# A change to a kernel

A Trainium2 kernel in raw Bass. Each change is traced through the code before it is run; then its result is given, and at the end why.

## The inputs

From the reference program:

~~~python
D_MODEL = 1024
BATCH = 1
SEQ = 512
DEPTH = 1
POOL_WIDTH = D_MODEL // 2
POOL_WINDOWS = (2, 4, 8, 16)
N_POOL_GROUPS = len(POOL_WINDOWS)
POOL_GROUP = POOL_WIDTH // N_POOL_GROUPS
N_HEADS = 8
HEAD_DIM = 64
ATTN_WIDTH = N_HEADS * HEAD_DIM
MOBA_BLOCK = 256
MOBA_TOPK = 3
Q_CHUNK = 32
D_FF = 4 * D_MODEL
N_BRANCHES = 2
IN_WIDTH = POOL_WIDTH + 3 * ATTN_WIDTH + N_BRANCHES * D_MODEL
EPS = 1e-6
NEG = -1e30
DEPTH_2 = 2
N_MIXERS = 2
N_DIFF_LAYERS = (DEPTH_2 + 1) // 2
N_SWA_LAYERS = DEPTH_2 // 2
DIFF_HEADS = 8
DIFF_HEAD_DIM = D_MODEL // DIFF_HEADS // 2
DIFF_Q_BLOCK = 128
SWA_Q_HEADS = 16
SWA_KV_HEADS = 4
SWA_GROUP = SWA_Q_HEADS // SWA_KV_HEADS
SWA_HEAD_DIM = D_MODEL // SWA_Q_HEADS
WINDOW = 128
SWA_BLOCK = WINDOW
ROPE_DIM = 64
ROPE_THETA = 10000.0
D_FF_2 = 2816
CONV_WIDTH = 3
PLE_DIM = 256
_drawn_inputs = setup_inputs
def setup_inputs(seed=0):
    out = dict(first_inputs(seed))
    for name, value in second_inputs(seed + 1).items():
        if name != "x":
            out[name + "_2"] = value
    return out
def setup_inputs(seed=0):
    import zlib
    import numpy as np
    out = dict(_drawn_inputs(seed))
    spreads = {}
    factors = {'norm_mix_pre': 3.202,
     'b_gate': 25.634,
     'pool_scale': 11.615,
     'norm_mix_post': 11.205,
     'norm_mlp_pre': 17.527,
     'norm_mlp_post': 13.638,
     'ple_norm_2': 52.101,
     'diff_lambda_2': 5.525,
     'diff_subln_2': 9.155,
     'swa_sinks_2': 29.904,
     'ffn_conv_b_2': 14.106,
     'attn_norm_2': 2.691,
     'ffn_norm_2': 5.331}
    for name, (base, spread) in spreads.items():
        noise = np.random.default_rng([zlib.crc32(name.encode()), seed]).standard_normal(out[name].shape)
        drawn = base * np.exp(spread * noise) if base else spread * noise
        out[name] = __import__('jax').numpy.asarray(drawn.astype(out[name].dtype))
    for name, factor in factors.items():
        out[name] = (out[name] * factor).astype(out[name].dtype)
    return out
~~~

## The kernel

This version passes the check below. Parts that the changes do not touch are left out, as marked.

~~~python
from contextlib import ExitStack
import numpy as np
import concourse.bass as bass
from concourse import mybir
F = mybir.dt.float32
R = mybir.dt.float32r
I32 = mybir.dt.int32
ACT = mybir.ActivationFunctionType
ALU = mybir.AluOpType
AX = mybir.AxisListType.X
S = 512
NC = 8
EPS = 1e-6
BIG = 3.0e38
NU = 6
LOOK = 4
NP = 3
# ... lines 18 to 20 left out
def vec_layout():
    at = 0
# ... lines 23 to 32 left out
        self.name, self.sem, self.n, self.at = name, None, 0, {}
    def mark(self, key, by=1):
        self.n += by
        self.at[key] = self.n
        return self.sem, by
# ... lines 38 to 40 left out
    def wait_ge(self, signal, key):
        value = 0 if isinstance(self.e, Count) else signal.at[key]
        if self.seen.get(signal.name, 0) < value:
            self.seen[signal.name] = value
            self.e.wait_ge(signal.sem, value)
class Count:
    def wait_ge(self, *a, **k):
        return self
    then_inc = dma_start = matmul = transpose = activation = tensor_tensor = tensor_scalar = wait_ge
    scalar_tensor_tensor = tensor_tensor_reduce = tensor_copy = stream_shuffle = reciprocal = wait_ge
    reduce_max = reduce_sum = memset = affine_select = wait_ge
class Pool:
    def __init__(self, views):
        self.views, self.free = dict(enumerate(views)), [(i, ()) for i in range(len(views))]
    def get(self):
        assert self.free, "no buffer is free"
        i, events = self.free.pop(0)
        return i, self.views[i], tuple(events)
    def release(self, i, *events):
        self.free.append((i, events))
    def lend(self, views, *events):
        for v in views:
            i = len(self.views)
            self.views[i] = v
            self.free.append((i, events))
    def take_back(self, first):
        gone = [x for x in self.free if x[0] >= first]
        self.free = [x for x in self.free if x[0] < first]
        assert len(gone) == len(self.views) - first
        for i, _ in gone:
            del self.views[i]
        return tuple(t for _, ts in gone for t in ts)
# ... lines 73 to 79 left out
        for run in (sync_program, gpsimd_program, scalar_program, tensor_program, vector_program):
# ... lines 81 to 89 left out
class Machine:
    def __init__(self, nc, ctx):
        def sb(name, shape, dt):
            return ctx.enter_context(nc.sbuf_tensor(name, shape, dt))
        self.ra = sb("ra", [128, 32, 2, S], R)
        self.h = sb("h", [128, NC, S], F)
        self.raw = sb("raw", [128, NP, 2, S], F)
        self.fa = sb("fa", [128, 8, S], F)
# ... lines 98 to 107 stand in the diff
        self.gbuf = sb("gbuf", [128, 4, S], F)
        self.cr = sb("cr", [128, S], F)[:, :]
        self.sr = sb("sr", [128, S], F)[:, :]
        self.banks = [ctx.enter_context(nc.psum_tensor(f"b{i}", [128, S], F)) for i in range(8)]
        self.lam = self.sm[:, 92:93]
        self.sink8 = self.sm[:, 76:92]
        self.subg = self.sm[:, 93:94]
        self.signals = {}
    def sig(self, name):
        return self.signals.setdefault(name, Signal(name))
    def hl(self, i):
        return self.ra[:, i, 0, :], self.ra[:, i, 1, :]
    def vc(self, name, i):
        return self.vec[:, V_COLS[name] + i:V_COLS[name] + i + 1]
# ... lines 122 to 131 left out
def sync_program(e, m, table):
    w = Lane(e)
    for n, (kind, a) in enumerate(table):
# ... lines 135 to 139 left out
        elif kind == "weights":
            slot, src, split_of_slot, landed = a
            if split_of_slot is not None:
                w.wait_ge(*split_of_slot)
            e.dma_start(m.raw[:, slot, :, :].rearrange("p a b -> p (a b)"), src).then_inc(*landed.mark(n, 16))
# ... lines 145 to 150 left out
def gpsimd_program(e, m, table):
    w = Lane(e)
    w_high, w_low, low, els = (m.sig(k) for k in ("w_high", "w_low_p", "low_p", "elem_p"))
    for n, (kind, a) in enumerate(table):
        if kind == "constants":
            e.memset(m.ident[:, :], 0.0).then_inc(*els.mark((n, 0)))
            e.memset(m.ones[:, :], 1.0).then_inc(*els.mark((n, 1)))
            w.wait_ge(els, (n, 0))
            e.affine_select(out=m.ident[:, :], in_=m.ident[:, :], compare_op=ALU.not_equal, fill=1.0, base=0,
                            pattern=[[-1, 128]], channel_multiplier=1).then_inc(*els.mark(n))
        elif kind == "split":
# ... lines 162 to 164 left out
            e.tensor_tensor(wl, src, wh.bitcast(F), ALU.subtract).then_inc(*w_low.mark(n))
        elif kind == "parts" and a[2] == "p":
# ... lines 167 to 169 left out
            w.wait_ge(m.sig("high"), n)
            e.tensor_tensor(dl, src, dh.bitcast(F), ALU.subtract).then_inc(*low.mark(n))
        elif kind == "square_add" and a[3] == "p":
            q, free, src, _, made, sum_ready = a
            w.wait_ge(m.sig("square"), n)
            w.wait_ge(*sum_ready)
            e.tensor_tensor(m.ssq[:, :], m.ssq[:, :], q, ALU.add).then_inc(*els.mark(n))
        elif kind == "rope" and a[6] == "p":
            sh, t1, sr = a[0], a[1], a[5]
            w.wait_ge(m.sig("rope_v"), (n, 0))
            w.wait_ge(*a[9])
            e.tensor_tensor(sh, sh, sr, ALU.mult).then_inc(*els.mark((n, 0)))
            w.wait_ge(m.sig("rope_v"), (n, 1))
            w.wait_ge(els, (n, 0))
            e.tensor_tensor(t1, t1, sh, ALU.add).then_inc(*els.mark(n))
        elif kind == "silu":
# ... lines 186 to 191 stand in the diff
    for n, (kind, a) in enumerate(table):
        if kind == "split":
            src, (wh, wl), landed, unit_used = a
            w.wait_ge(*landed)
            if unit_used is not None:
                w.wait_ge(*unit_used)
            e.activation(wh, src, ACT.Copy).then_inc(*w_high.mark(n))
        elif kind == "parts":
# ... lines 200 to 202 left out
            e.activation(dh, src, ACT.Copy).then_inc(*high.mark(n))
# ... lines 204 to 206 left out
        elif kind == "input_high":
# ... lines 208 to 210 left out
            e.activation(uh, src, ACT.Copy, scale=g).then_inc(*high.mark(n))
# ... lines 212 to 216 left out
        elif kind == "square_add":
            q, free, src, _, made, sum_ready = a
# ... lines 219 to 221 left out
        elif kind == "copy_rb":
# ... lines 223 to 226 left out
            e.activation(m.rb[:, :], m.banks[STB][:, :], ACT.Copy).then_inc(*act.mark(n))
# ... lines 228 to 230 left out
            e.activation(dst, r, ACT.Sin).then_inc(*act.mark(n))
        elif kind == "exp_diff":
            parts, nm, su, bias_done = a
            w.wait_ge(*bias_done)
            for c, (b, dst, free) in enumerate(parts):
                for t in free:
                    w.wait_ge(*t)
# ... lines 238 to 248 stand in the diff
            for t in free:
                w.wait_ge(*t)
            e.activation(dst, src, ACT.Copy).then_inc(*high.mark(n))
        elif kind == "out_high":
            oh, src, pv_done = a
            w.wait_ge(*pv_done)
            e.activation(oh, src, ACT.Copy).then_inc(*high.mark(n))
        elif kind == "gate":
            z, b, rb, bias, free, mm_done = a
            w.wait_ge(m.sig("evac"), n)
            e.activation(z, z, ACT.Sigmoid, bias=bias).then_inc(*act.mark(n))
        elif kind == "copy_out":
# ... lines 261 to 264 left out
            e.activation(dst, m.banks[b][:, :], ACT.Copy).then_inc(*act.mark(n))
        elif kind == "relu2":
            z, b, rb, free, mm_done = a
            w.wait_ge(m.sig("evac"), n)
            e.activation(z, z, ACT.Square).then_inc(*act.mark(n))
        elif kind == "lambda":
            z, landed = a
            w.wait_ge(m.sig("stat_v"), (n, 1))
            e.activation(z[:, 386:388], z[:, 384:386], ACT.Exp).then_inc(*act.mark(n))
# ... lines 274 to 279 left out
        elif kind == "conv_one":
# ... lines 281 to 284 left out
            e.activation(y, z, ACT.Identity, scale=mid, bias=cb).then_inc(*act.mark(n))
# ... lines 286 to 289 left out
        elif kind == "ple":
            j, b, z, y, rb, copied, free, h_done, mm_done = a
            w.wait_ge(m.sig("evac"), (n, 0))
            e.activation(z, z, ACT.Sigmoid).then_inc(*act.mark(n))
def tensor_program(e, m, table):
    w = Lane(e)
    mm, score, turned, pv, stat = (m.sig(k) for k in ("mm", "score", "turned", "pv", "stat_t"))
    for n, (kind, a) in enumerate(table):
        if kind == "mm":
# ... lines 299 to 305 left out
            for j, b in enumerate(bs):
                c = (q * len(bs) + j) * 128
                ps = m.banks[b][:, :]
                e.matmul(ps, wh[:, c:c + 128], xh, start=start, stop=False)
                e.matmul(ps, wh[:, c:c + 128], xl, start=False, stop=False)
                last = e.matmul(ps, wl[:, c:c + 128], xh, start=False, stop=stop)
                if stop or j == len(bs) - 1:
                    last.then_inc(*mm.mark((n, j)))
        elif kind == "hold" and a[0] == "pe":
# ... lines 315 to 324 stand in the diff
            e.matmul(ps, qh[rr, qs], kl[rr, ks], start=False, stop=True).then_inc(*score.mark(n))
        elif kind == "turn":
            b, src, blocks, free, made = a
            for t in free + made:
                w.wait_ge(*t)
            for q in range(blocks):
                x = e.transpose(m.banks[b][:, 128 * q:128 * q + 128], src[:, 128 * q:128 * q + 128], m.ident[:, :])
            x.then_inc(*turned.mark(n))
        elif kind == "pv":
# ... lines 334 to 345 left out
            x.then_inc(*pv.mark(n))
# ... lines 347 to 364 left out
        elif kind == "pool_mm":
# ... lines 366 to 368 left out
            ps = m.banks[b][:, :]
            e.matmul(ps, pwh[:, cs], gh, start=True, stop=False)
            e.matmul(ps, pwh[:, cs], gl, start=False, stop=False)
            e.matmul(ps, pwl[:, cs], gh, start=False, stop=True).then_inc(*mm.mark((n, 0)))
def vector_program(e, m, table):
    w = Lane(e)
    evac, low, soft, els, stat, rope = (m.sig(k) for k in ("evac", "low_v", "soft_v", "elem_v", "stat_v", "rope_v"))
    banks = m.banks
    for n, (kind, a) in enumerate(table):
# ... lines 378 to 393 left out
        elif kind == "square_add" and a[3] == "v":
            q, free, src, _, made, sum_ready = a
# ... lines 396 to 422 left out
        elif kind == "angles":
            ang, n1, nh, r, free, landed, shift, add = a
# ... lines 425 to 437 left out
            e.tensor_scalar(nh, n1, 2.0 ** -12, MAGIC, ALU.mult, ALU.add).then_inc(*rope.mark((n, 5)))
# ... lines 439 to 441 left out
            e.scalar_tensor_tensor(out=n1, in0=nh, scalar=-4096.0, in1=n1, op0=ALU.mult,
                                   op1=ALU.add).then_inc(*rope.mark((n, 7)))
            src, k = ang, 7
            for cc in (C1, C2, C3):
                w.wait_ge(rope, (n, k))
                e.scalar_tensor_tensor(out=r, in0=nh, scalar=-4096.0 * cc, in1=src, op0=ALU.mult,
                                       op1=ALU.add).then_inc(*rope.mark((n, k + 1)))
                w.wait_ge(rope, (n, k + 1))
                e.scalar_tensor_tensor(out=r, in0=n1, scalar=-cc, in1=r, op0=ALU.mult,
                                       op1=ALU.add).then_inc(*rope.mark((n, k + 2)))
                src, k = r, k + 2
            w.wait_ge(rope, (n, k))
            e.tensor_scalar(r, r, add, None, ALU.add).then_inc(*rope.mark((n, k + 1)))
            w.wait_ge(rope, (n, k + 1))
            e.tensor_scalar(r, r, 3.1415925, -3.1415925, ALU.min, ALU.max).then_inc(*rope.mark(n))
        elif kind == "sine":
            dst, r, reduced, which = a
            if which:
                w.wait_ge(m.sig("act"), n)
                e.tensor_scalar(dst, dst, m.vc("sgn", 0), None, ALU.mult).then_inc(*rope.mark(n))
        elif kind == "row_max":
            mx, b, score_done, free = a
            w.wait_ge(*score_done)
            for t in free:
                w.wait_ge(*t)
            e.reduce_max(mx, banks[b][:, :], AX).then_inc(*soft.mark(n))
        elif kind == "bias_diff":
            nm, mx, made = a
            w.wait_ge(*made)
            e.tensor_scalar(nm, mx, -0.125, None, ALU.mult).then_inc(*soft.mark(n))
        elif kind == "reciprocal":
            su, summed = a
            w.wait_ge(*summed)
            e.reciprocal(su, su).then_inc(*soft.mark(n))
        elif kind == "lambda_scale":
            su, made = a
            w.wait_ge(*made)
            e.tensor_scalar(su, su, m.lam, None, ALU.mult).then_inc(*soft.mark(n))
        elif kind == "combine":
            pa, pb, su, inverse, scaled = a
            w.wait_ge(*inverse)
            e.tensor_scalar(pa, pa, su[:, 0:1], None, ALU.mult).then_inc(*soft.mark((n, 0)))
            w.wait_ge(soft, (n, 0))
# ... lines 485 to 509 stand in the diff
            e.tensor_tensor(dl, src, dh.bitcast(F), ALU.subtract).then_inc(*low.mark(n))
        elif kind == "scaled_out":
            z, b, rb, free, mm_done = a
            w.wait_ge(*mm_done)
            w.wait_ge(*rb)
            for t in free:
                w.wait_ge(*t)
            e.tensor_tensor(z, banks[b][:, :], m.rb[:, :], ALU.mult).then_inc(*evac.mark(n))
# ... lines 518 to 525 left out
        elif kind == "rope":
# ... lines 527 to 530 left out
            e.stream_shuffle(sh, banks[b][:, :], SWAP).then_inc(*rope.mark((n, 0)))
# ... lines 532 to 534 left out
            e.tensor_tensor(t1, banks[b][:, :], cr, ALU.mult).then_inc(*rope.mark((n, 1)))
            if eng == "v":
# ... lines 537 to 539 left out
                e.tensor_tensor(t1, t1, sh, ALU.add).then_inc(*rope.mark(n))
        elif kind == "double":
# ... lines 542 to 545 left out
            e.tensor_tensor(dst[:, width:S], src[:, width:S], src[:, 0:S - width], ALU.add).then_inc(*els.mark((n, 0)))
            e.tensor_copy(dst[:, 0:width], src[:, 0:width]).then_inc(*els.mark(n))
        elif kind == "mean":
# ... lines 549 to 551 left out
            e.tensor_tensor(dst[:, 0:16], src[:, 0:16], m.vec[:, c:c + 16], ALU.mult).then_inc(*els.mark((n, 0)))
            w.wait_ge(els, (n, 0))
            e.tensor_tensor(dst[:, 0:16], dst[:, 0:16], x[:, 0:16], ALU.subtract).then_inc(*els.mark((n, 1)))
            e.scalar_tensor_tensor(out=dst[:, 16:S], in0=src[:, 16:S], scalar=1.0 / (2 << g), in1=x[:, 16:S],
                                   op0=ALU.mult, op1=ALU.subtract).then_inc(*els.mark(n))
# ... lines 557 to 562 left out
        elif kind == "gate":
            z, b, rb, bias, free, mm_done = a
# ... lines 565 to 683 left out
        self.last = {}
        build(self, m, A, out)
    def row(self, kind, *args):
        self.rows.append((kind, args))
        return len(self.rows) - 1
    def done(self, engine, name, key):
        self.last[engine] = (self.m.sig(name), key)
        return self.last[engine]
    def now(self, engine):
        return (self.last[engine],) if engine in self.last else ()
def build(sc, m, A, out):
    h, fa, sm, banks, vec, hl, vc = m.h, m.fa, m.sm, m.banks, m.vec, m.hl, m.vc
    row, done, now, plan = sc.row, sc.done, sc.now, sc.plan
# ... lines 697 to 702 left out
    bank_free = [()] * 8
# ... lines 704 to 710 left out
        slot = k % NP
        name, i = plan[k]
        sig = m.sig(f"raw{slot}")
# ... lines 714 to 716 left out
        slot = k % NP
# ... lines 718 to 740 left out
    def tick(n):
        bgn[0] += n
        if bgn[0] >= 9:
            bgn[0] = 0
            if bg:
                bg.pop(0)()
# ... lines 747 to 749 left out
    def linear(name, G, K, rhs, ntiles, evac, lb, first=0, hooks=None, order=None):
        kk = 4 // G
        base = first * K // 4
        step = 0
        for g in range(ntiles // G):
# ... lines 755 to 762 left out
            for ku in range(K // kk):
                u, parts, split_done = next_unit(name, order[ku] if order else base + g * (K // kk) + ku)
# ... lines 765 to 780 left out
    def run(gen):
        for _ in gen:
            pass
    clock = [0]
    def outputs(name, part, ready, evac, opens):
        def one(i):
            return linear(name, 2, 8, part, 2, evac, [2 * i, 2 * i + 1], first=2 * i,
                          order=[3 * i, 3 * i + 1, 3 * i + 2, 9 + i])
# ... lines 789 to 803 left out
    T = Pool([m.tmp[:, i, :] for i in range(NT)])
    T.lend([m.gbuf[:, i, :] for i in range(4)])
    def split(dst, src, made, eng="v", free=()):
# ... lines 807 to 813 left out
        bank_free[STB] = ((m.sig("stat_v"), (n, 0)),)
# ... lines 815 to 818 left out
        bank_free[STB] = None
        return done("pe", "stat_t", n)
    def add_square(src, made, eng="v"):
# ... lines 822 to 840 left out
        bank_free[STB] = (stat["rb"],)
    nin = [0]
    def load(dst, src, *before):
        sig = m.sig(f"in{nin[0]}")
        nin[0] += 1
        return (sig, row("load", sig, dst, src, before))
    h_tok = [(load(h[:, 0, :], A["x"][:, 0, :]),)]
    t_vec = load(vec[:, :], A["vec"])
    for i, (a, b) in enumerate(((1, 2), (2, 4), (4, 6), (6, 8))):
# ... lines 850 to 856 stand in the diff
    row("hold", "dve", (t_id,))
    row("hold", "act", (t_vec,))
    row("hold", "dve", (t_vec,))
    u_tok = [None] * NC
    def make_u(k, gain, free, eng="v"):
        uh, ul = U[k]
        g = vc(*gain)
# ... lines 864 to 871 left out
    made = [0]
# ... lines 873 to 893 left out
        def f():
            (i0, ang, f0), (i1, n1, f1), (i2, nh, f2), (i3, r, f3) = (T.get() for _ in range(4))
            t_pos = load(ang.bitcast(I32), A["pos"], *f0)
            n = row("angles", ang, n1, nh, r, (*f1, *f2, *f3), t_pos, shift, add)
            reduced = done("ve", "rope_v", n)
            dst = rope[:, which, :]
            def sine():
                n = row("sine", dst, r, reduced, which)
                v = done("ac", "act", n)
                if which:
                    v = done("ve", "rope_v", n)
                for i in (i0, i1, i2, i3):
                    T.release(i, v)
                t_rope.append(v)
            for _ in range(5):
                later(lambda: None)
            later(sine)
        return f
    sbk = [2, 3]
    tbk = [4, 5]
    obk = 6
    def rot(l):
        b = l.pop(0)
        l.append(b)
        return b
    def attention(kind, nun, spu, lat_t, lat_v, Q, KT, VT, span, O, gen, rate, PTb):
        acts = {}
        order = [0]
        PRI = (0.6, 3, 0.55, 0.7, 3.5)
        def at(slot, f, pri=1):
            order[0] += 1
            acts.setdefault(slot, []).append((pri, order[0], f))
        P = [[fa[:, 4 * b + i, :] for i in range(4)] for b in range(2)]
        p_free = {}
        pt = [[m.ra[:, PTb + 2 * p + z, :, :].rearrange("p a (b c) -> p (a b) c", b=2)
               for z in range(2)] for p in range(2)]
        pt_free = [(), ()]
        p_tok = {}
        small = {}
        def s_tile(t, i, comp=None):
            lo, hi = span(i)
            b = rot(sbk)
            qh, ql, rw, qt = Q(t)
            kh, kl, krow, kt_ = KT(t)
# ... lines 938 to 1007 stand in the diff
        def turn(t, i):
            k = (t % 2) * 4 + i
            lo, hi = span(i)
            nb = (hi - lo) // 128
            b = rot(tbk)
            a = P[t % 2][i]
            n = row("turn", b, a, nb, bank_free[b], (p_tok[(t, i)],))
            x = done("pe", "turned", n)
            p_free[k] = (x,)
            k0 = lo // 128
            h0 = 128 * (i % 2)
            dst = [pt[i // 2][z][:, k0:k0 + nb, h0:h0 + 128] for z in range(2)]
            src = banks[b][:, 0:128 * nb].rearrange("p (a b) -> p a b", b=128)
            free = pt_free[i // 2] if i % 2 == 0 else ()
            hi = done("ac", "high", row("turn_high", dst[0], src, x, free))
            bank_free[b] = None
            def low():
                lo = done("ve", "low_v", row("turn_low", dst[1], dst[0], src, hi))
                bank_free[b] = (lo,)
                small[(t, i)] = lo
            sched(1, low)
        def pv(t, pr):
            vh, vl, vt = VT(t)
            ready = (*vt, small[(t, 2 * pr)], small[(t, 2 * pr + 1)])
            if pr == 0:
                ready += tuple(bank_free[obk])
                bank_free[obk] = None
            parts = []
            for kt in range(4):
                qs = [i for i in (2 * pr, 2 * pr + 1) if span(i)[0] <= 128 * kt < span(i)[1]]
                if qs:
                    parts.append((-len(qs), kt, 128 * (qs[0] % 2), 128 * (qs[-1] % 2) + 128))
            parts.sort()
            last = done("pe", "pv", row("pv", (vh, vl), pt[pr], pr, parts, obk, ready))
            pt_free[pr] = (last,)
            if pr == 1:
                O(t, last, sched)
        slot_now = [0]
        def sched(d, f):
            at(slot_now[0] + d, f, 0)
        def start(slot, t, i):
            bias, expo, norm1, norm2, norm3 = soft(t, i)
# ... lines 1050 to 1061 left out
        live = True
        slot = 0
        while slot <= max(acts):
            slot_now[0] = clock[0] = slot
            for _ in range(rate(slot)):
                if live and next(gen, "end") == "end":
                    live = False
            if not live:
                tick(9)
            todo = acts.get(slot, [])
            while todo:
                todo.sort(key=lambda z: z[:2])
                todo.pop(0)[2]()
# ... lines 1075 to 1080 stand in the diff
        def turn_v():
            tb = rot(tbk)
            x = done("pe", "turned", row("turn", tb, z, 4, bank_free[tb], (v,)))
            T.release(i, x)
            vtoks[dst] = split(hl(dst), banks[tb][:, :], (x,))
            bank_free[tb] = vtoks[dst]
        return v, turn_v
    vtoks = {}
    def rope_tile(dst, b, tok, free, done_f, eng=None):
# ... lines 1090 to 1097 left out
        def parts():
            y = split(hl(dst), t1, (g,), eng="v" if first else "p", free=free())
            T.release(j, *y)
            done_f(y)
        later(lambda: None)
        later(parts)
        return ((m.sig("rope_v"), (n, 1)),)
    t_cr = [None]
    QK = X0
    VV = X0 + 4
    OO = X0 + 6
# ... lines 1109 to 1116 stand in the diff
            v = done("ve", "evac", row("scaled_q", z, b, vc("qs", j), stat["rb"], free, tok))
            def parts():
                y = split(hl(QK + (j % 2) * 2), z, (v,), eng="p", free=now("pe"))
                T.release(i, *y)
                qk_tok[("q", j)] = y
            later(parts)
            return (v,)
        return f
    def evac_k1(j):
        def f(_, b, tok):
            i, z, free = T.get()
            v = done("ve", "evac", row("scaled_out", z, b, stat["rb"], free, tok))
            def parts():
                y = split(hl(QK + (j % 2) * 2 + 1), z, (v,), eng="p", free=now("pe"))
                T.release(i, *y)
                qk_tok[("k", j)] = y
            later(parts)
            return (v,)
        return f
    def evac_v(dst, key):
        def f(_, b, tok):
            v, turn_v = v_tile(dst, b, tok)
            turns.append((turn_v, key))
            return (v,)
# ... lines 1141 to 1144 left out
    def evac_p(g, b, tok):
# ... lines 1146 to 1158 left out
        def parts():
# ... lines 1160 to 1167 left out
    def flush_turns():
        while turns:
            f, key = turns.pop(0)
# ... lines 1171 to 1190 left out
    def O1(t, pv_done, sched):
        j, r = t // 2, 64 * (t % 2)
        oh, ol = (z[r:r + 64, :] for z in hl(OO + j))
        src = banks[obk][r:r + 64, :]
        hi = done("ac", "high", row("out_high", oh, src, pv_done))
        def low():
            lo = done("ve", "low_v", row("out_low", ol, oh, src, hi))
            bank_free[obk] = (lo,)
            o_tok[j] = o_tok.get(j, ()) + (lo,)
        sched(1, low)
    def Q1(t):
        j = t // 2
        return (*hl(QK + (j % 2) * 2), 64 * (t % 2), qk_tok[("q", j)])
    def K1(t):
        j = t // 2
        return (*hl(QK + (j % 2) * 2 + 1), 64 * (t % 2), qk_tok[("k", j)])
    def V1(t):
        j = t // 2
        return (*hl(VV + j % 2), qk_tok[("v", j, VV + j % 2)])
    ahead = gen1()
    for _ in range(6):
        next(ahead)
    flush()
# ... lines 1214 to 1221 stand in the diff
    def pool_products():
        for g in range(4):
            b = rot(LB7)
            n = row("pool_mm", pw_parts, slice(128 * g, 128 * g + 128), hl(PY + g), b, (*bank_free[b], *pw_tok, *p_in[g]))
            t = done("pe", "mm", (n, 0))
            i, z, free = T.get()
            v = done("ve", "evac", row("pool_scale", z, b, g, t, free))
            bank_free[b] = (v,)
# ... lines 1230 to 1236 left out
        def f(j, b, tok):
            i, z, free = T.get()
            n = row("gate", z, b, stat["rb"], vc("b_gate", base + j), free, tok)
            v = done("ve", "evac", n)
            sg[(base, j)] = (i, z, done("ac", "act", n))
            return (v,)
# ... lines 1243 to 1301 left out
        def f(j, b, tok):
            q = j - 4 * blk
            i, z, free = T.get()
            n = row("relu2", z, b, stat["rb"], free, tok)
            v = done("ve", "evac", n)
            a_tok[(blk, q)] = split(hl(a_slot(blk, q)), z, (done("ac", "act", n),), free=a_free.get(blk - 2, ()))
            T.release(i, *a_tok[(blk, q)])
            return (v,)
        return f
    def evac_acc(first, last, then):
        def f(j, b, tok):
            dst = y_chunk(j)
            if first:
                y_tok[j] = done("ac", "act", row("copy_out", dst, b, tok, h_tok[j]))
            else:
                y_tok[j] = done("ve", "evac", row("accumulate", dst, b, tok, y_tok[j]))
            t = y_tok[j]
            if last:
                then(j)
            return (t,)
        return f
    def small_consts():
        i, z, free = T.get()
# ... lines 1325 to 1346 left out
    QK, VV, OO, PT2 = X0, X0 + 4, X0 + 6, X0 + 14
    o_tok2 = {}
    def resid(nxt, free):
        def f(j, b, tok):
            v = done("ve", "evac", row("residual", h[:, j, :], banks[b][:, :], (tok,), h_tok[j]))
            h_tok[j] = (v,)
            later(lambda: later_u(j, nxt, free))
            return (v,)
# ... lines 1355 to 1359 left out
        base = QK + (hd % 2) * 2
# ... lines 1361 to 1382 left out
    ahead = gen2()
    for _ in range(8):
# ... lines 1385 to 1389 left out
        bank_free[obk] = (z_t,)
# ... lines 1391 to 1415 left out
    def ffn2(l, nxt_gain):
        gv = {}
        def evac_conv(b, val, ntile):
            def f(j, bk, tok):
                ch = j + (FF2 if val else 0)
                left, mid, right = (vc("cw", (l * 3 + z) * 2 * FF2 + ch) for z in range(3))
                cb = vc("cb", l * 2 * FF2 + ch)
                i, z, f1 = T.get()
                q = (j - 4 * b)
                v = done("ve", "evac", row("scaled_out", z, bk, stat["rb"], f1, tok))
                d = {}
                def one():
                    if val:
                        d["i"], d["y"], f2 = T.get()
                    else:
                        d["y"], f2 = g_buf[q], g_free.get(q, ())
                    d["a"] = done("ac", "act", row("conv_one", d["y"], z, mid, cb, v, f2))
                def two():
                    n = row("conv_two", d["y"], z, left, right, d["a"], (g_buf[q], gv[(b, q)]) if val else None)
                    d["x"] = done("ve", "elem_v", n)
                    if val:
                        T.release(i, (m.sig("elem_v"), (n, 1)))
                        g_free[q] = (d["x"],)
                def three():
                    y = d["y"]
                    if val:
                        a_tok[(b, q)] = split(hl(a_slot(b, q)), y, (d["x"],), free=a_free.get(b - 2, ()))
                        T.release(d["i"], *a_tok[(b, q)])
                    else:
                        n = row("silu", z, y, d["x"])
                        done("ac", "act", n)
                        gv[(b, q)] = done("gp", "elem_p", n)
                        T.release(i, gv[(b, q)])
                tiles.append((one, two, three))
                if len(tiles) == ntile:
                    ts = list(tiles)
                    tiles.clear()
                    for s in range(ntile + 2):
                        later(lambda s=s: [ts[s - z][z]() for z in (2, 1, 0) if 0 <= s - z < ntile])
                return (v,)
# ... lines 1456 to 1470 left out
        NBK = 6
        for b in range(NBK + 1):
            if b < NBK:
                G = 4 if b < 5 else 2
                sfx = "" if G == 4 else "t"
                fst = 4 * b if G == 4 else 0
                off = 0 if G == 4 else 20
# ... lines 1478 to 1481 left out
            if b >= 1:
                K = 4 if b - 1 < 5 else 2
                rh = lambda k, b=b: (*hl(a_slot(b - 1, k)), a_tok[(b - 1, k)])
                last = b == NBK
# ... lines 1486 to 1519 left out
        if nxt_gain:
            U[:] = U_B
        run(linear(f"p_g{l}4", 4, 8, rhs_g, 4, evac_pg, LB7, hooks={1: spread_now}))
        run(linear(f"p_g{l}1", 1, 8, rhs_g, 4, lambda j, b, t: evac_pg(4 + j, b, t), LB7))
        flush()
        stat["rb_free"] = now("ve")
        back = T.take_back(NT)
# ... lines 1527 to 1534 stand in the diff
    row("hold", "dve", crsr_free)
    evac_first = [evac_v(VV + j, ("v", j, VV + j)) for j in range(2)]
    evac_first += [lambda _, b, t, j=j: rope_tile(KK + j, b, t, lambda: fr3, lambda y: k3.update({KK + j: y}),
                                                  ("p", "v")[j])
                   for j in range(2)]
    def proj_q(j):
        yield from linear("s_q", 1, 8, rhs_u, 1, lambda _, b, t: rope_tile(
            QK + j % 2, b, t, lambda: now("pe"), lambda y: qk_tok.update({("q3", j): y})),
            LB2, first=j, hooks={3: flush_turns})
    def gen3():
        for j in range(1, 8):
            yield from proj_q(j)
        ev_o[0] = resid(("ffn", 8), now("pe"))
        yield from outputs("s_o", lambda k: (*hl(OO + k), o_tok[k]), lambda k: len(o_tok.get(k, ())) == 2, ev_o[0],
                           (0, 64, 68))
    run(linear("s_first", 4, 8, rhs_u, 4, lambda j, b, t: evac_first[j](0, b, t), [0, 1, 2, 3],
               hooks={6: cols_now, 7: begin}))
    run(proj_q(0))
    ahead = gen3()
    for _ in range(7):
# ... lines 1555 to 1569 stand in the diff
    flush()
    ffn2(1, None)
    cols_now()
    t = spread(0, stat["root"])
    stored = m.sig("stored")
    for k in range(NC):
        v = done("ve", "elem_v", row("final", k, t, h_tok[k]))
        if k % 2:
# ... lines 1578 to 1580 left out
def lay(w, G):
    K, N = w.shape
# ... lines 1583 to 1591 left out
def half_interleave(w):
    K, N = w.shape
# ... lines 1594 to 1598 left out
def shape_constants():
# ... lines 1600 to 1604 left out
    qs = (2.0 ** (hd + 1 - 3)).astype(np.float32)
# ... lines 1606 to 1610 left out
    alibi = np.where(d >= 0, -d, np.float32(-BIG)).astype(np.float32)
    c = np.arange(384)[None, :] - 128
    band = np.where(np.abs(c - p[:, None]) <= 128, 0.0, -BIG).astype(np.float32)
    return invf, sgn, qs, icnt, alibi, band
def layout(i):
    i = {k: np.asarray(v) for k, v in i.items()}
    invf, sgn, qs, icnt, alibi, band = shape_constants()
# ... lines 1618 to 1677 left out
~~~

## The check

Each version is built for the chip and then run in the instruction-level simulator with its race detector on. The run must end, and the outputs must be finite and agree with the reference within bounds. A version can fail by a data race, a semaphore race, a deadlock, NaN or inf, wrong values, a read of memory that it has not written, or a refusal by the build. The simulator fills memory that was never written with NaN and refuses most reads of bytes that still belong to an earlier tile.

## Change 1, to the kernel above

~~~diff
--- before.py
+++ after.py
@@ -98,10 +98,10 @@
         self.tmp = sb("tmp", [128, NT, S], F)
         self.ssq = sb("ssq", [128, S], F)
         self.rb = sb("rb", [128, S], F)
-        self.mask = sb("mask", [128, S], F)
+        self.mask = sb("mask", [128, 642], F)
         self.rope = sb("rope", [128, 2, S], F)
         self.ident = sb("ident", [128, 128], F)
-        self.ones = sb("ones", [128, 128], F)
+        self.ones = sb("ones", [128, 2], F)
         self.vec = sb("vec", [128, NV], F)
         self.sm = sb("sm", [128, 96], F)
         self.smi = sb("smi", [128, 4], I32)
@@ -186,6 +186,10 @@
             z, y, conv = a
             w.wait_ge(m.sig("act"), n)
             e.tensor_tensor(y, y, z, ALU.mult).then_inc(*els.mark(n))
+        elif kind == "normalize" and a[2] == "p":
+            p, su, _, inverse = a
+            w.wait_ge(*inverse)
+            e.tensor_scalar(p, p, su, 1.0, ALU.mult, ALU.mult).then_inc(*els.mark(n))
 def scalar_program(e, m, table):
     w = Lane(e)
     w_high, high, square, act, soft = (m.sig(k) for k in ("w_high", "high", "square", "act", "soft_a"))
@@ -238,11 +242,9 @@
                 e.activation(dst, m.banks[b][:, :], ACT.Exp, bias=nm[:, c:c + 1], scale=0.125,
                              accum_out=su[:, c:c + 1]).then_inc(*soft.mark((n, c)))
         elif kind == "exp":
-            p, nm, sl, su, es, sink, bias_done = a
-            w.wait_ge(*bias_done)
-            e.activation(p, p, ACT.Exp, bias=nm, scale=sl, accum_out=su).then_inc(*soft.mark((n, 0)))
-            if es is not None:
-                e.activation(es, sink, ACT.Exp, bias=nm).then_inc(*soft.mark((n, 1)))
+            p, nm, su, min_done = a
+            w.wait_ge(*min_done)
+            e.activation(p, p, ACT.Exp, bias=nm, scale=-1.0, accum_out=su).then_inc(*soft.mark(n))
         elif kind == "turn_high":
             dst, src, turned, free = a
             w.wait_ge(*turned)
@@ -315,10 +317,10 @@
             for t in a[1]:
                 w.wait_ge(*t)
         elif kind == "score":
-            b, nk, (qh, ql), (kh, kl), row, i, lo, free, ready = a
+            b, c0, nk, (qh, ql), (kh, kl), row, i, lo, free, ready = a
             for t in free + ready:
                 w.wait_ge(*t)
-            ps = m.banks[b][:, 0:nk]
+            ps = m.banks[b][:, c0:c0 + nk]
             rr, qs, ks = slice(row, row + 64), slice(128 * i, 128 * i + 128), slice(lo, lo + nk)
             e.matmul(ps, qh[rr, qs], kh[rr, ks], start=True, stop=False)
             e.matmul(ps, ql[rr, qs], kh[rr, ks], start=False, stop=False)
@@ -485,25 +487,26 @@
             w.wait_ge(*scaled)
             e.scalar_tensor_tensor(out=pa, in0=pb, scalar=su[:, 1:2], in1=pa, op0=ALU.mult,
                                    op1=ALU.add).then_inc(*soft.mark(n))
-        elif kind == "mask_max":
-            p, b, nk, mk, mx, score_done, free = a
+        elif kind == "mask_min":
+            p, src, mk, sl, nm, score_done, free = a
             w.wait_ge(*score_done)
             for t in free:
                 w.wait_ge(*t)
-            e.tensor_tensor_reduce(p, banks[b][:, 0:nk], mk, 1.0, -BIG, ALU.add, ALU.max,
-                                   mx).then_inc(*soft.mark(n))
-        elif kind == "bias":
-            nm, mx, s8, sl, made = a
-            w.wait_ge(*made)
-            e.tensor_scalar(nm, mx, s8, -sl, ALU.max, ALU.mult).then_inc(*soft.mark(n))
-        elif kind == "add_sink":
-            su, es, made = a
-            w.wait_ge(*made)
-            e.tensor_tensor(su, su, es, ALU.add).then_inc(*soft.mark(n))
-        elif kind == "normalize":
-            p, su, inverse = a
+            e.tensor_tensor_reduce(p, src, mk, -sl, BIG, ALU.add, ALU.min, nm).then_inc(*soft.mark(n))
+        elif kind == "normalize" and a[2] == "v":
+            p, su, _, inverse = a
             w.wait_ge(*inverse)
             e.tensor_scalar(p, p, su, 1.0, ALU.mult, ALU.mult).then_inc(*soft.mark(n))
+        elif kind == "sink_column":
+            b, t, free = a
+            for f in free:
+                w.wait_ge(*f)
+            e.tensor_copy(banks[b][:, 384:385], m.sink8[:, t:t + 1]).then_inc(*soft.mark(n))
+        elif kind == "zero_columns":
+            for f in a[0]:
+                w.wait_ge(*f)
+            e.memset(m.mask[:, 384:385], 0.0).then_inc(*soft.mark((n, 0)))
+            e.memset(m.mask[:, 641:642], 0.0).then_inc(*soft.mark(n))
         elif kind in ("turn_low", "out_low"):
             dl, dh, src, rounded = a
             w.wait_ge(*rounded)
@@ -850,7 +853,7 @@
         if plan and i < NP:
             put_weights(i)
         h_tok += [(load(h[:, a:b, :], A["x"][:, a:b, :]),)] * (b - a)
-    t_cst = load(m.mask[:, :], A["alibi"])
+    t_cst = load(m.mask[:, 0:S], A["alibi"])
     n = row("constants")
     t_id = done("gp", "elem_p", n)
     row("hold", "pe", (t_id,))
@@ -938,70 +941,37 @@
             if comp is not None:
                 rw = krow = 64 * comp
             assert rw == krow
-            n = row("score", b, hi - lo, (qh, ql), (kh, kl), rw, i, lo, bank_free[b], (*qt, *kt_))
+            n = row("score", b, 0, hi - lo, (qh, ql), (kh, kl), rw, i, lo, bank_free[b], (*qt, *kt_))
             bank_free[b] = None
             return b, hi - lo, done("pe", "score", n)
         def soft(t, i):
             k = (t % 2) * 4 + i
             free2 = p_free.get((k, "s"), ())
             d = {}
-            if kind == "diff":
-                base = 24 + 8 * (k % 4)
-                a = P[t % 2][i]
-                ti, pb, tfree = T.get()
-                mx, nm, su = (sm[:, base + 2 * z:base + 2 * z + 2] for z in range(3))
-                parts = []
-                for comp in range(2):
-                    b, nk, ts = s_tile(t, i, comp)
-                    n = row("row_max", mx[:, comp:comp + 1], b, ts, free2)
-                    v = done("ve", "soft_v", n)
-                    parts.append((b, (a, pb)[comp], (p_free.get(k, ()), tfree)[comp]))
-                def bias():
-                    d["m"] = done("ve", "soft_v", row("bias_diff", nm, mx, v))
-                def expo():
-                    n = row("exp_diff", parts, nm, su, d["m"])
-                    d["x"] = done("ac", "soft_a", (n, 1))
-                    for c, (b, _, _) in enumerate(parts):
-                        bank_free[b] = ((m.sig("soft_a"), (n, c)),)
-                def norm1():
-                    d["r"] = done("ve", "soft_v", row("reciprocal", su, d["x"]))
-                def norm2():
-                    d["l"] = done("ve", "soft_v", row("lambda_scale", su[:, 1:2], d["r"]))
-                def norm3():
-                    v = done("ve", "soft_v", row("combine", a, pb, su, d["r"], d["l"]))
-                    T.release(ti, v)
-                    p_free[(k, "s")] = (v,)
-                    p_tok[(t, i)] = v
-                return bias, expo, norm1, norm2, norm3
-            base = 24 + 4 * k
-            mx, nm, su, es = (sm[:, base + z:base + z + 1] for z in range(4))
-            lo, hi = span(i)
-            a = P[t % 2][i][:, 0:hi - lo]
-            b, nk, ts = s_tile(t, i)
-            off = moff(i)
-            n = row("mask_max", a, b, nk, m.mask[:, off:off + nk], mx, ts, (*p_free.get(k, ()), *free2))
-            v = done("ve", "soft_v", n)
-            bank_free[b] = (v,)
-            if kind == "moba":
-                sl, s8 = 2.0 ** -(t + 1), -BIG
-            else:
-                sl, s8 = 0.125, m.sink8[:, t:t + 1]
+            base = 24 + 8 * (k % 4)
+            a = P[t % 2][i]
+            ti, pb, tfree = T.get()
+            mx, nm, su = (sm[:, base + 2 * z:base + 2 * z + 2] for z in range(3))
+            parts = []
+            for comp in range(2):
+                b, nk, ts = s_tile(t, i, comp)
+                n = row("row_max", mx[:, comp:comp + 1], b, ts, free2)
+                v = done("ve", "soft_v", n)
+                parts.append((b, (a, pb)[comp], (p_free.get(k, ()), tfree)[comp]))
             def bias():
-                d["m"] = done("ve", "soft_v", row("bias", nm, mx, s8, sl, v))
+                d["m"] = done("ve", "soft_v", row("bias_diff", nm, mx, v))
             def expo():
-                if kind == "moba":
-                    n = row("exp", a, nm, sl, su, None, None, d["m"])
-                    d["x"] = done("ac", "soft_a", (n, 0))
-                else:
-                    n = row("exp", a, nm, sl, su, es, vc("sinks", t), d["m"])
-                    d["x"] = done("ac", "soft_a", (n, 1))
+                n = row("exp_diff", parts, nm, su, d["m"])
+                d["x"] = done("ac", "soft_a", (n, 1))
+                for c, (b, _, _) in enumerate(parts):
+                    bank_free[b] = ((m.sig("soft_a"), (n, c)),)
             def norm1():
-                if kind != "moba":
-                    d["x"] = done("ve", "soft_v", row("add_sink", su, es, d["x"]))
+                d["r"] = done("ve", "soft_v", row("reciprocal", su, d["x"]))
             def norm2():
-                d["r"] = done("ve", "soft_v", row("reciprocal", su, d["x"]))
+                d["l"] = done("ve", "soft_v", row("lambda_scale", su[:, 1:2], d["r"]))
             def norm3():
-                v = done("ve", "soft_v", row("normalize", a, su, d["r"]))
+                v = done("ve", "soft_v", row("combine", a, pb, su, d["r"], d["l"]))
+                T.release(ti, v)
                 p_free[(k, "s")] = (v,)
                 p_tok[(t, i)] = v
             return bias, expo, norm1, norm2, norm3
@@ -1075,6 +1045,116 @@
             slot += 1
         run(gen)
         return (*now("pe"), *now("ve"), *now("ac"))
+    def attention_pairs(npairs, lat, lat_v, Q, KT, VT, span, c0, before_scores, mask_of, slope, O, gen, rate, PTb,
+                        norm):
+        acts = {}
+        order = [0]
+        def at(slot, f, pri=1):
+            order[0] += 1
+            acts.setdefault(slot, []).append((pri, order[0], f))
+        PB = Pool([fa[:, i, :] for i in range(8)])
+        pt = [[m.ra[:, PTb + 2 * p + z, :, :].rearrange("p a (b c) -> p (a b) c", b=2)
+               for z in range(2)] for p in range(2)]
+        pt_free = [(), ()]
+        tile = {}
+        small = {}
+        slot_now = [0]
+        def sched(d, f):
+            at(slot_now[0] + d, f, 0)
+        def scores(t, i):
+            lo, hi = span(i)
+            nk = hi - lo
+            k, p, free = PB.get()
+            nm, su = (sm[:, 24 + 4 * k + z:25 + 4 * k + z] for z in range(2))
+            b = rot(sbk)
+            qh, ql, rw, qt = Q(t)
+            kh, kl, krow, kt_ = KT(t)
+            assert rw == krow
+            if before_scores:
+                before_scores(t, i, b)
+            n = row("score", b, c0(i), nk, (qh, ql), (kh, kl), rw, i, lo, bank_free[b], (*qt, *kt_))
+            done("pe", "score", n)
+            mk, made = mask_of(t, i)
+            wide = mk.shape[-1]
+            n = row("mask_min", p[:, 0:wide], banks[b][:, c0(i):c0(i) + wide], mk, slope(t), nm, (m.sig("score"), n),
+                    (*free, *made))
+            v = done("ve", "soft_v", n)
+            bank_free[b] = (v,)
+            tile[(t, i)] = dict(k=k, p=p, nm=nm, su=su, wide=wide, nb=nk // 128, k0=lo // 128, v=v)
+        def expo(t, i):
+            x = tile[(t, i)]
+            x["v"] = done("ac", "soft_a", row("exp", x["p"][:, 0:x["wide"]], x["nm"], x["su"], x["v"]))
+        def invert(t, i):
+            x = tile[(t, i)]
+            x["v"] = done("ve", "soft_v", row("reciprocal", x["su"], x["v"]))
+        def normalize(t, i):
+            x = tile[(t, i)]
+            n = row("normalize", x["p"][:, 0:128 * x["nb"]], x["su"], norm, x["v"])
+            x["v"] = done("ve", "soft_v", n) if norm == "v" else done("gp", "elem_p", n)
+        def turn(t, i):
+            x = tile[(t, i)]
+            nb, k0 = x["nb"], x["k0"]
+            b = rot(tbk)
+            turned = done("pe", "turned", row("turn", b, x["p"], nb, bank_free[b], (x["v"],)))
+            PB.release(x["k"], turned)
+            h0 = 128 * (i % 2)
+            dst = [pt[i // 2][z][:, k0:k0 + nb, h0:h0 + 128] for z in range(2)]
+            src = banks[b][:, 0:128 * nb].rearrange("p (a b) -> p a b", b=128)
+            hi = done("ac", "high", row("turn_high", dst[0], src, turned, pt_free[i // 2] if i % 2 == 0 else ()))
+            bank_free[b] = None
+            def low():
+                lo = done("ve", "low_v", row("turn_low", dst[1], dst[0], src, hi))
+                bank_free[b] = (lo,)
+                small[(t, i)] = lo
+            sched(1, low)
+        def pv(t, pr):
+            vh, vl, vt = VT(t)
+            ready = (*vt, small[(t, 2 * pr)], small[(t, 2 * pr + 1)])
+            if pr == 0:
+                ready += tuple(bank_free[obk])
+                bank_free[obk] = None
+            parts = []
+            for kt in range(4):
+                qs = [i for i in (2 * pr, 2 * pr + 1) if span(i)[0] <= 128 * kt < span(i)[1]]
+                if qs:
+                    parts.append((-len(qs), kt, 128 * (qs[0] % 2), 128 * (qs[-1] % 2) + 128))
+            parts.sort()
+            last = done("pe", "pv", row("pv", (vh, vl), pt[pr], pr, parts, obk, ready))
+            pt_free[pr] = (last,)
+            if pr == 1:
+                O(t, last, sched)
+        def both(f, p, i):
+            f(2 * p, i)
+            f(2 * p + 1, i)
+        for p in range(npairs):
+            for i in range(4):
+                s0 = 8 * p + 2 * i
+                at(s0, lambda p=p, i=i: both(scores, p, i), 0.6)
+                at(s0 + 1, lambda p=p, i=i: both(expo, p, i), 1)
+                at(s0 + 2, lambda p=p, i=i: both(invert, p, i), 0.55)
+                at(s0 + 2, lambda p=p, i=i: both(normalize, p, i), 0.7)
+            for z in range(2):
+                t, s0 = 2 * p + z, 8 * p + lat + 4 * z
+                for i in range(4):
+                    at(s0 + i, lambda t=t, i=i: turn(t, i), 1)
+                at(s0 + 1 + lat_v, lambda t=t: pv(t, 0), 0)
+                at(s0 + 3 + lat_v, lambda t=t: pv(t, 1), 0)
+        live = True
+        slot = 0
+        while slot <= max(acts):
+            slot_now[0] = clock[0] = slot
+            for _ in range(rate(slot)):
+                if live and next(gen, "end") == "end":
+                    live = False
+            if not live:
+                tick(9)
+            todo = acts.get(slot, [])
+            while todo:
+                todo.sort(key=lambda z: z[:2])
+                todo.pop(0)[2]()
+            slot += 1
+        run(gen)
+        return (*now("pe"), *now("ve"), *now("ac"))
     def v_tile(dst, b, tok):
         i, z, free = T.get()
         v = done("ve", "evac", row("scaled_out", z, b, stat["rb"], free, tok))
@@ -1109,8 +1189,6 @@
     PY = X0 + 10
     PT1 = X0 + 14
     qk_tok = {}
-    def moff(i):
-        return 384 - 128 * i
     def evac_q1(j):
         def f(_, b, tok):
             i, z, free = T.get()
@@ -1214,8 +1292,9 @@
     pw_i, pw_raw, pw_free = T.get()
     row("hold", "dve", (t_cst,))
     t_pw = load(pw_raw, A["pool_w"], *pw_free)
-    att_done = attention("moba", 8, 4, 3, 2, Q1, K1, V1, lambda i: (0, 128 * (i + 1)), O1, ahead,
-                         lambda s: (2 if s < 6 else 3) if s < 24 else 2, PT1)
+    att_done = attention_pairs(4, 6, 2, Q1, K1, V1, lambda i: (0, 128 * (i + 1)), lambda i: 0, None,
+                               lambda t, i: (m.mask[:, 384 - 128 * i:512], ()), lambda t: 2.0 ** -(t + 1), O1, ahead,
+                               lambda s: (2 if s < 6 else 3) if s < 24 else 2, PT1, "v")
     pw_parts = hl(PT1 + 2)
     pw_tok = split(pw_parts, pw_raw, (t_pw,), free=(att_done[0],))
     T.release(pw_i, *pw_tok)
@@ -1527,8 +1606,17 @@
         T.lend([m.gbuf[:, q, :] for q in range(4)], *[t for q in range(4) for t in g_free[q]])
         return back
     crsr_free = ffn2(0, ("attn", 8))
-    t_m = load(m.mask[:, 0:384], A["band"], *now("ve"))
-    row("hold", "dve", (t_m,))
+    masked = now("ve")
+    t_band = (load(m.mask[:, 0:384], A["band"], *masked), load(m.mask[:, 385:641], A["band"][:, 0:256], *masked))
+    n = row("zero_columns", masked)
+    t_band += (done("ve", "soft_v", n),)
+    sunk = {}
+    def before_scores(t, i, b):
+        if i == 0:
+            sunk[t] = (done("ve", "soft_v", row("sink_column", b, t, bank_free[b])),)
+    def mask_of(t, i):
+        lo = (128, 0, 0, 385)[i]
+        return m.mask[:, lo:(385, 385, 385, 642)[i]], (*t_band, *sunk[t])
     QK, KK, VV, OO, PT3 = X0, X0 + 2, X0 + 4, 0, X0 + 6
     k3 = {}
     fr3 = now("pe")
@@ -1555,15 +1643,14 @@
         next(ahead)
     flush()
     o_tok.clear()
-    def moff(i):
-        return 128 if i == 0 else 0
     def kv_of(t):
         return (t // 2) // 4
-    attention("swa", 16, 4, 3, 2,
-              lambda t: (*hl(QK + (t // 2) % 2), 64 * (t % 2), qk_tok[("q3", t // 2)]),
-              lambda t: (*hl(KK + kv_of(t)), 64 * (t % 2), k3[KK + kv_of(t)]),
-              lambda t: (*hl(VV + kv_of(t)), qk_tok[("v", kv_of(t), VV + kv_of(t))]),
-              lambda i: (max(0, 128 * i - 128), min(S, 128 * i + 256)), O1, ahead, lambda s: 1 if s < 64 else 2, PT3)
+    attention_pairs(8, 6, 2,
+                    lambda t: (*hl(QK + (t // 2) % 2), 64 * (t % 2), qk_tok[("q3", t // 2)]),
+                    lambda t: (*hl(KK + kv_of(t)), 64 * (t % 2), k3[KK + kv_of(t)]),
+                    lambda t: (*hl(VV + kv_of(t)), qk_tok[("v", kv_of(t), VV + kv_of(t))]),
+                    lambda i: (max(0, 128 * i - 128), min(S, 128 * i + 256)), lambda i: (128, 0, 0, 128)[i],
+                    before_scores, mask_of, lambda t: 0.125, O1, ahead, lambda s: 1 if s < 64 else 2, PT3, "p")
     flush()
     stat["rb_free"] = now("ve")
     run(linear("s_o", 2, 8, lambda k: (*hl(OO + k), o_tok[k]), 2, ev_o[0], LB7, first=6))
~~~

### Trace

1. Hunks in order.
- `mask` goes from 512 to 642 floats per partition and `ones` from 128 to 2.
- GpSimd gains `normalize` when `a[2] == "p"`, signalling `elem_p`.
- ScalarE `exp` loses the sink activation, takes scale -1.0 and marks `soft_a` at `n`.
- `score` gains a start column `c0` in the bank.
- VectorE: `mask_min` replaces `mask_max`. `bias` and `add_sink` go. `normalize` is split by engine. `sink_column` writes PSUM column 384, and `zero_columns` writes mask columns 384 and 641.
- The alibi load is narrowed to `0:S`.
- `soft` keeps only its diff branch, with `c0` 0.
- `attention_pairs` is new: pool `PB` over `fa`, small columns from 24, banks `sbk`, `tbk`, `obk`.
- The first and third attentions call it. The band is loaded twice, and `hold` on `t_m` becomes tokens in `mask_of`.

2. Space. `mask` adds 130*4 = 520 bytes and `ones` gives back 126*4 = 504, a net 16 bytes per partition. The whole total cannot be formed because NT and NV are not printed. The uses of `ones` beyond its memset lie in left-out lines, so whether two columns suffice is not decided here.

3. Arithmetic of `mask_min`: `tensor_tensor_reduce(p, src, mk, -sl, BIG, ALU.add, ALU.min, nm)`. With the scale applied after the add, p = -sl*(score+mask) and nm = min p = -sl*max. Then `exp` with scale -1.0 gives exp(sl*(score+mask) - sl*max). Does a masked entry overflow? -3.0e38 times -0.5 is 1.5e38, and times -0.125 is 3.75e37; both are finite and give exp 0. The sink enters as `sink8`, and the old code compared `sink8` with unscaled scores and multiplied by 0.125. So -0.125*sink8 is the right form, and `accum_out` adds its exponential to `su`. The removed `add_sink` is covered. The Trainium skill does not state this instruction's scale order, so that part stays a small uncertainty.

4. Windows in the third attention.
- i=0: span (0,256), c0 128, nk 256 writes 128:384. The mask is 128:385, wide 257, so the source is bank 128:385, with the sink last.
- i=1: span (0,384), c0 0, mask 0:385, source 0:385.
- i=2: span (128,512), nk 384, same mask and source.
- i=3: span (256,512), c0 128, mask 385:642, source 128:385. Band columns 0:256 match keys that start 128 before the query block.

`normalize` and `turn` use 128*nb columns only (256 or 384), so the sink does not reach the product. In the first attention `m.mask[:, 384 - 128*i:512]` has width 128(i+1), which equals nk.

5. Who writes the extra mask columns? The loads cover 0:384 and 385:641, and `zero_columns` covers 384 and 641. All three tokens are in `t_band`, and `mask_min` waits for `(*free, *made)`. The removed hold is replaced. The loads wait on `masked`, a VectorE token taken after the first FFN, past the earlier mask readers.

6. Is the sink column in the bank for i=1..3, since it is written only at i=0? Each slot calls scores for 2p and then 2p+1, and `rot(sbk)` alternates two banks, so a given t keeps its bank through all four i. Matmuls write at most columns 0:384. Page "PSUM — Partial Sum Buffer" of the Trainium skill says the first matmul of a group clears written bits over the bank and leaves the other data. Column 384 therefore survives.

7. Pool `PB` holds 8 buffers. Pair p takes two at slots 8p, 8p+2, 8p+4, 8p+6. Turns release one per slot from 8p+6 to 8p+13. At slot 8p in the middle, six are held from the previous pair, and two more make eight. Turns in 8p and 8p+1 leave six, then two more again make eight. The last trip behaves alike, since priority 0.6 runs before 1 and still finds two free. The assertion holds. Columns run up to 24+28+1 = 53, inside 96.

8. Turn and product order for t=2p. Turns fall at 8p+6..8p+9; `pv(t,0)` is at 8p+9 and its second low part was made at 8p+8. `pv(t,1)` is at 8p+11, with its low part at 8p+10. The next head's turn i=0 at 8p+10 sees `pt_free[0]` from 8p+9, and turn i=2 at 8p+12 follows `pv(t,1)`. `obk` is released by the `O1` low part at 8p+12, before `pv(2p+1,0)` at 8p+13. The last product is at 8p+15; whether gen1 rewrites that V slot earlier depends on left-out lines.

9. GpSimd `normalize` has its data and scalar in SBUF, waits for the reciprocal's `soft_v`, and its `elem_p` mark is waited for by `turn`. The operands are legal and the chain is complete.

10. Is `sink_column` ordered against the matmuls into the same bank? `before_scores` does `sunk[t] = (done("ve", "soft_v", row("sink_column", b, t, bank_free[b])),)` and leaves `bank_free[b]` alone. The next line is `row("score", b, c0(i), nk, ..., bank_free[b], (*qt, *kt_))`. Take p=1, t=2, i=0: `bank_free[b]` is the `mask_min` of t=0, i=3. VectorE waits for that token and copies into column 384. TensorE waits for the same token plus Q and K, then writes 128:384 of the same bank, all partitions. Neither waits for the other.

11. Does a later wait close it? `sunk[t]` goes only into `mask_of`, hence into `mask_min` on VectorE. That orders the reader after both writers, not the writers between themselves. Q and K tokens come from splits traced earlier than the sink row. The bytes are disjoint, so values are safe in either order. The bank is nevertheless shared: the Trainium skill, on "PSUM — Partial Sum Buffer", says a TensorE write and a VectorE write in one bank and quadrant at once are a collision even at disjoint columns, and that guarding goes by bank. The pair stays open for every t of the third attention.

12. Weighing. Arithmetic, windows, pool counts and the turn/product chains close. The unordered TensorE and VectorE writes into one score bank come first, once per head in the third attention, and nothing orders them on any schedule. The residual doubt is whether the detector judges by bank or by byte; by byte the pair would be clean. Below it rank the unseen uses of `ones` and the unseen V rewrite. The forecast is a reported bank conflict at `sink_column` against `score`.

Verdict before the run: it fails with a data race (chance of passing: 39 in 100).

### Result

The version failed with a data race.

~~~text
PsumBankConflict: PSUM bank conflict (core 0): PE WRITE(b2) and the earlier DVE WRITE(b2) both use PSUM bank 2, partitions 0-31, and nothing orders them: the earlier instruction is DVE instruction #1363 and engine PE is only synchronized with DVE instructions through #1359.
Prior Instruction I-20033 : DVE TensorCopy out=[dt.float32@b2_set+384:[[512, 128], [1, 1]]] in=[dt.float32@sm_set+76:[[96, 128], [1, 1]]]  update:S[soft_v]++1
Current Instruction I-13713 :  PE Matmult wait:S[low_v]>=212 out=[dt.float32@b2_set+128:[[512, 128], [1, 256]]] in=[dt.float32r@ra_set+16384:[[32768, 64], [1, 256]], dt.float32r@ra_set+14336:[[32768, 64], [1, 128]]] start_tensor_calc=True stop_tensor_calc=False tile_size=(64, 128) tile_position=(0, 0) 
~~~

## Trying a fix

Step 10 found it: DVE #1363, the TensorCopy from `sm` column 76 (head 0) to b2+384, is `sink_column`. The PE Matmult at b2+128, 256 wide, is its `score`; PE is synchronized only through DVE #1359. The score must also wait for the sink's token.

~~~diff
--- before.py
+++ after.py
@@ -1615,4 +1615,5 @@
         if i == 0:
             sunk[t] = (done("ve", "soft_v", row("sink_column", b, t, bank_free[b])),)
+            bank_free[b] = (*bank_free[b], *sunk[t])
     def mask_of(t, i):
         lo = (128, 0, 0, 385)[i]
~~~

`scores` reads `bank_free[b]` after `before_scores`, so every head's first matmul now waits for its sink copy. The copy waits only for older tokens, so no cycle forms. Tiles i=1 to 3 follow through `mask_min`. No count or space changes. What remains is a fault hidden in the third attention, such as the kept column 384 or the mask's scale order; both look sound, so a pass is likely. Chance of passing: 85 in 100.

The patched version passed the check.

The run confirms that the added token closes the conflict and that no second fault shows in the simulator; the patched version was not run on a chip. It cures the fault: each head's first score matmul waits for the copy. Given up is the overlap of that copy with the first tile's matmuls. The old tokens kept in `bank_free[b]` are redundant, since the copy already waits for them.

## Why change 1 failed

The deciding rule is that two engines' accesses to one PSUM bank and quadrant must be ordered even at disjoint columns; the message applies it and the PSUM page of the Trainium skill states it. Before the change the sink stayed in SBUF, and the printed attention code had no VectorE write into a score bank ahead of its matmul.

On a chip. The two can overlap; the PSUM page then reports error 1004 and a VectorE write that is mostly dropped, here the sink value.

The trace in hindsight. Steps 10 and 11 decided it, and both hold. Step 10 worked through t=2, while the reported pair is t=0; the mechanism is the same.

The message settles step 12's doubt whether the detector judges by bank or by byte: it judges by bank.

Step 2 (uses of `ones`, total space) and the end of step 8 (rewriting of the V slot) rested on left-out lines, and step 3 left the scale order of `tensor_tensor_reduce` uncertain. The patched version keeps all of these unchanged and passes, so in the simulator none is a fault.

To carry over. When a change adds an access by one engine to a PSUM bank and quadrant that another engine also uses, check that the two accesses are ordered, directly or through other waits, even at disjoint columns; a later reader that waits for two writers does not order them against each other.
